# A change to a kernel

A Trainium2 kernel in Tile. Each change is traced through the code before it is run; then its result is given, and at the end why.

## The inputs

From the reference program:

~~~python
D_MODEL = 1024
BATCH = 1
SEQ = 256
DEPTH = 2
MEM_LEN = 256
DA_HEADS = 8
DA_HEAD_DIM = 64
DA_V_DIM = 2 * DA_HEAD_DIM
DA_WIDTH = DA_HEADS * DA_V_DIM
QK_WIDTH = DA_HEADS * 2 * DA_HEAD_DIM
LAMBDA_INIT_SCALE = 0.1
CONV_WIDTH = 512
CONV_K = 3
MEM_HEADS = 4
MEM_HEAD_DIM = 128
MEM_WIDTH = MEM_HEADS * MEM_HEAD_DIM
N_BRANCH = 3
ROPE_THETA = 10000.0
Q_BLOCK = 128
N_EXPERTS = 16
N_GROUPS = 4
EXPERTS_PER_GROUP = N_EXPERTS // N_GROUPS
TOP_K = 2
D_FF_EXPERT = 512
EXPERT_BLOCK = 128
LN_EPS = 1e-5
RMS_EPS = 1e-5
DEEPNORM_ALPHA = (2 * DEPTH) ** 0.25
DEEPNORM_BETA = (8 * DEPTH) ** -0.25
IN_SIZES = (QK_WIDTH, QK_WIDTH, DA_WIDTH, CONV_WIDTH, CONV_WIDTH, CONV_WIDTH, MEM_WIDTH, N_BRANCH * D_MODEL)
IN_COLS = sum(IN_SIZES)
IN_SPLITS = tuple(sum(IN_SIZES[:i + 1]) for i in range(len(IN_SIZES) - 1))
kernel_name = 'hybrid_diffattn_shortconv_memxattn_grouped_moe'
~~~

The reference program's inputs, by name, type and shape:

~~~text
x: float32 [1, 256, 1024]
mem: float32 [1, 256, 1024]
positions: int32 [1, 256]
w_in: float32 [2, 1024, 8192]
lambda_q1: float32 [2, 64]
lambda_k1: float32 [2, 64]
lambda_q2: float32 [2, 64]
lambda_k2: float32 [2, 64]
diff_subln_g: float32 [2, 128]
conv_w: float32 [2, 3, 512]
w_mem_kv: float32 [2, 1024, 1024]
w_br_attn: float32 [2, 1024, 1024]
w_br_conv: float32 [2, 512, 1024]
w_br_mem: float32 [2, 512, 1024]
w_out: float32 [2, 1024, 1024]
ln1_g: float32 [2, 1024]
ln1_b: float32 [2, 1024]
ln2_g: float32 [2, 1024]
ln2_b: float32 [2, 1024]
w_router: float32 [1024, 16]
router_bias: float32 [16]
w_exp_gate: float32 [2, 16, 1024, 512]
w_exp_up: float32 [2, 16, 1024, 512]
w_exp_down: float32 [2, 16, 512, 1024]
~~~

## The kernel

This version passes the check below.

~~~python
import math
from contextlib import ExitStack, nullcontext
import numpy as np
import concourse.bass as bass
import concourse.tile as tile
from concourse import mybir
from concourse.bass import ds
from concourse._compat import with_exitstack
F32 = mybir.dt.float32
F32R = mybir.dt.float32r
BF = mybir.dt.bfloat16
I32 = mybir.dt.int32
AF = mybir.ActivationFunctionType
OP = mybir.AluOpType
AX = mybir.AxisListType
PE = mybir.EngineType.PE
D = 1024
S = 256
DEPTH = 2
H = 8
KD = D // 128
E = 16
EG = 4
CAP = 64
FF = 512
ALPHA = (2 * DEPTH) ** 0.25
EPS = 1e-5
NEG = -1.0e30
LAM = [0.8 - 0.6 * math.exp(-0.3 * l) for l in range(DEPTH)]
TWO_PI = 2.0 * math.pi
C1 = 6.28125
C2 = float(np.float32(math.floor((TWO_PI - C1) * 2 ** 20) / 2 ** 20))
C3 = float(np.float32(TWO_PI - C1 - C2))
MAGIC = 12582912.0
REV = (0, 0, 0, 1)
WARM = 20
WARM2 = 0
FILL = 20700
NU = 5
BETWEEN = 3
AHEAD = 8
MORE = 3
STEADY = 9
HL_BUFS = 6
S_BUFS = 12
X_BUFS = 3
L_BUFS = 15
@with_exitstack
def trunk(ctx: ExitStack, tc: tile.TileContext, x, mem, positions, w_in, lq1, lk1, lq2, lk2, subln, conv_w,
          w_kv, w_ba, w_bc, w_bm, w_out, ln1_g, ln1_b, ln2_g, ln2_b, w_router, r_bias, w_eg, w_eu, w_ed,
          cst, out):
    nc = tc.nc
    const = ctx.enter_context(tc.tile_pool(name="const", bufs=1))
    sb = ctx.enter_context(tc.tile_pool(name="sb", bufs=1))
    ps = ctx.enter_context(tc.tile_pool(name="ps", bufs=1, space=bass.MemoryType.PSUM))
    ctx.enter_context(tc.manual_schedule(engines={PE}))
    def bank(shape, tag="g", dtype=F32):
        return ps.tile(shape, dtype, name="ps_" + tag, tag=tag, bufs=4)
    def big(shape, dtype, name):
        return sb.tile(shape, dtype, name=name, tag="L", bufs=L_BUFS)
    def small(shape, dtype, name):
        return sb.tile(shape, dtype, name=name, tag="S", bufs=S_BUFS)
    def other(shape, dtype, name):
        return sb.tile(shape, dtype, name=name, tag="X", bufs=X_BUFS)
    def row_bcast(src, n):
        return bass.AP(tensor=src.tensor, offset=src.offset, ap=[[0, 128], [1, n]])
    def ws(w, c0):
        return [((slice(0, 8),), w[:, c0:c0 + 256].rearrange("(k p) n -> p k n", p=128))], (8, 256)
    def mv(w, r0, c0):
        return [((slice(0, 4),), w[r0:r0 + 512, c0:c0 + 512].rearrange("(k p) n -> p k n", p=128))], (4, 512)
    def proj_tiles(w, p):
        return [([((slice(0, 4),), w[2 * p + i].rearrange("(p k) n -> p k n", p=128)[:, h * 4:h * 4 + 4, :])], (4, 512))
                for h in range(2) for i in range(2)]
    def down_tiles(w, p):
        return [([((slice(0, 2),), w[2 * p + i].rearrange("(p k) n -> p k n", p=128)[:, h * 2:h * 2 + 2, :])], (2, 1024))
                for h in range(2) for i in range(2)]
    def rows(w, r0):
        return [((slice(0, 2),), w[r0:r0 + 256, :].rearrange("(k p) n -> p k n", p=128))], (2, 1024)
    plan = []
    def plan_mem(l):
        plan.extend([ws(w_kv[l], 0), ws(w_kv[l], 256), mv(w_kv[l], 0, 512), mv(w_kv[l], 512, 512)])
    for l in range(DEPTH):
        wi = w_in[l]
        plan_mem(l)
        for p in range(4):
            plan += [ws(wi, p * 256), ws(wi, 1024 + p * 256)]
            if p % 2 == 0:
                c = 2048 + (p // 2) * 512
                plan += [mv(wi, 0, c), mv(wi, 512, c)]
        plan += [ws(wi, 4608), ws(wi, 4864)]
        for j in range(2):
            plan += [ws(wi, 4096 + j * 256), ws(wi, 3584 + j * 256), ws(wi, 3072 + j * 256)]
        for j in range(4):
            c = j * 256
            plan += [ws(wi, 5120 + i * 1024 + c) for i in range(3)]
            if 0 < j < 3:
                plan.append(rows(w_out[l], c - 256))
            plan.append(ws(w_ba[l], c))
            plan.append(([((slice(0, 4),), w_bc[l][:, c:c + 256].rearrange("(k p) n -> p k n", p=128)),
                          ((slice(4, 8),), w_bm[l][:, c:c + 256].rearrange("(k p) n -> p k n", p=128))],
                         (8, 256)))
        plan += [rows(w_out[l], 512), rows(w_out[l], 768)]
        plan += proj_tiles(w_eg[l], 0) + proj_tiles(w_eu[l], 0)
        for p in range(E // 2):
            if p + 1 < E // 2:
                plan += proj_tiles(w_eg[l], p + 1)
            plan += down_tiles(w_ed[l], p)
            if p + 1 < E // 2:
                plan += proj_tiles(w_eu[l], p + 1)
    raws = {}
    state = {"fetched": 0, "taken": 0, "ahead": AHEAD}
    def fetch():
        i = state["fetched"]
        if i >= len(plan):
            return
        state["fetched"] = i + 1
        parts, (a, b) = plan[i][:2]
        t = sb.tile([128, a, b], F32, name="raw", tag="L", bufs=L_BUFS)
        for (sl,), src in parts:
            nc.sync.dma_start(t[:, sl, :], src)
        raws[i] = t
    def ahead(n=None):
        if n is not None:
            state["ahead"] = n
        while state["fetched"] < min(len(plan), state["taken"] + state["ahead"]):
            fetch()
    def after(ins):
        return tc.issue_after(ins.ins) if ins is not None else nullcontext()
    halves, ready = [], []
    def pump(n=1):
        while n > 0:
            if not halves:
                i = state["taken"]
                if i == len(plan):
                    return
                state["taken"] = i + 1
                raw = raws.pop(i)
                a, b = plan[i][1]
                for h in range(2):
                    if (a, b) == (8, 256):
                        halves.append((raw[:, :, h * 128:(h + 1) * 128], [128, 8, 128]))
                    else:
                        halves.append((raw[:, h * (a // 2):(h + 1) * (a // 2), :], [128, a // 2, b]))
            src, shape = halves.pop(0)
            hi = sb.tile(shape, F32R, name="hi", tag="hi", bufs=HL_BUFS)
            lo = sb.tile(shape, F32R, name="lo", tag="lo", bufs=HL_BUFS)
            with after(state.get("act")):
                nc.scalar.activation(hi, src, AF.Copy)
            with after(state.get("dve")):
                nc.vector.tensor_tensor(lo, src, hi.bitcast(F32), op=OP.subtract)
            ready.append((hi, lo))
            n -= 1
            if not halves:
                ahead()
    def whole():
        assert not halves and not ready
        i = state["taken"]
        state["taken"] = i + 1
        ahead()
        return raws.pop(i)
    def use():
        if not ready:
            pump()
        return ready.pop(0)
    def take():
        return use(), use()
    def split(hi, lo, src, scale=None):
        if scale is None:
            return (nc.scalar.activation(hi, src, AF.Copy),
                    nc.vector.tensor_tensor(lo, src, hi.bitcast(F32), op=OP.subtract))
        nc.scalar.activation(hi, src, AF.Copy, scale=scale)
        nc.vector.scalar_tensor_tensor(lo, src, scale, hi.bitcast(F32), op0=OP.mult, op1=OP.subtract)
    mm = nc.tensor.matmul
    def ws_block(dst, w, act, k0=0, n=8):
        (wh, wl), (ah, al) = w, act
        for k in range(n):
            mm(dst, wh[:, k0 + k, :], ah[:, k, :], start=(k == 0), stop=False)
            mm(dst, wh[:, k0 + k, :], al[:, k, :], start=False, stop=False)
        for k in range(n):
            mm(dst, wl[:, k0 + k, :], ah[:, k, :], start=False, stop=(k == n - 1))
    ones = const.tile([128, 128], F32, name="ones")
    jp = const.tile([128, 128], I32, name="jp")
    nc.gpsimd.iota(jp, pattern=[[1, 128]], base=0, channel_multiplier=-1)
    mts = {}
    def load_mem(l, eng):
        mt = big([128, 2, D], F32, "mt")
        for t in range(2):
            eng.dma_start(mt[:, t, :], mem[0, t * 128:(t + 1) * 128, :])
        mts[l] = mt
    load_mem(0, nc.sync)
    fetch()
    fetch()
    xt = big([128, 2, D], F32, "xt")
    for t in range(2):
        nc.sync.dma_start(xt[:, t, :], x[0, t * 128:(t + 1) * 128, :])
    ahead()
    posi = small([128, S], I32, "posi")
    nc.scalar.dma_start(posi, row_bcast(positions[0], S))
    cc = const.tile([128, 2], F32, name="cc")
    nc.scalar.dma_start(cc, cst)
    prow = small([62, 128], F32, "prow")
    r0 = 0
    for a, n in ((subln, DEPTH), (conv_w.rearrange("l i (b p) -> (l i b) p", p=128), 12 * DEPTH),
                 (ln1_g.rearrange("l (k p) -> (l k) p", p=128), KD * DEPTH),
                 (ln1_b.rearrange("l (k p) -> (l k) p", p=128), KD * DEPTH),
                 (lq1, 1), (lk1, 1), (lq2, 1), (lk2, 1)):
        src = a if n > 1 else bass.AP(tensor=a.tensor, offset=a.offset, ap=[[128, 1], [1, 128]])
        nc.gpsimd.dma_start(prow[r0:r0 + n, :], src)
        r0 += n
    wr_raw = small([128, KD, E], F32, "wr_raw")
    nc.gpsimd.dma_start(wr_raw, w_router.rearrange("(k p) e -> p k e", p=128))
    rb = const.tile([128, E], F32, name="rb")
    nc.gpsimd.dma_start(rb, row_bcast(r_bias, E))
    i64 = const.tile([128, CAP], F32, name="i64")
    nc.gpsimd.iota(i64, pattern=[[1, CAP]], base=1, channel_multiplier=0, allow_small_or_imprecise_dtypes=True)
    dec16 = const.tile([128, E], F32, name="dec16")
    nc.gpsimd.iota(dec16, pattern=[[-1, E]], base=E, channel_multiplier=0, allow_small_or_imprecise_dtypes=True)
    ident = const.tile([128, 128], F32, name="ident")
    nc.vector.tensor_scalar(ident, jp, 0.0, None, op0=OP.is_equal)
    identb = const.tile([128, 128], BF, name="identb")
    nc.vector.tensor_copy(identb, ident)
    before = const.tile([128, 128], BF, name="before")
    nc.vector.tensor_scalar(before, jp, 0.0, None, op0=OP.is_gt)
    cmask = const.tile([128, 128], F32, name="cmask")
    nc.vector.tensor_scalar(cmask, jp, 0.0, NEG, op0=OP.is_gt, op1=OP.mult)
    onesb = const.tile([128, 128], BF, name="onesb")
    nc.vector.memset(onesb, 1.0)
    nc.gpsimd.memset(ones, 1.0)
    mhalf = const.tile([128, 4], F32, name="mhalf")
    nc.gpsimd.memset(mhalf, -0.5)
    cmask2 = cmask[:, None, :].to_broadcast([128, 2, 128])
    def transposed(src):
        th, tl = big([128, KD, S], F32R, "th"), big([128, KD, S], F32R, "tl")
        for k in range(0, KD, 2):
            b = bank([128, 2, S])
            for a in range(2):
                for t in range(2):
                    nc.tensor.transpose(b[:, a, t * 128:(t + 1) * 128],
                                        src[:, t, (k + a) * 128:(k + a + 1) * 128], ident)
            state["last"] = split(th[:, k:k + 2, :], tl[:, k:k + 2, :], b)
        return th, tl
    def gain_shift(g, b):
        gb = big([128, 2, D], F32, "gb")
        nc.gpsimd.dma_start(gb[:, 0, :], row_bcast(g, D))
        nc.gpsimd.dma_start(gb[:, 1, :], row_bcast(b, D))
        return gb
    def rsqrt(v):
        nc.gpsimd.tensor_scalar(v, v, EPS, None, op0=OP.add)
        nc.gpsimd.tensor_tensor(v, v, mhalf[:, 0:1], op=OP.pow)
    def residual(xt, acc, st, t):
        sm = sb.tile([128, 2], F32, name="rsum", bufs=2)
        nm, rstd = st[:, 0, t:t + 1], st[:, 1, t:t + 1]
        for c in range(2):
            v = xt[:, t, c * 512:(c + 1) * 512]
            nc.vector.scalar_tensor_tensor(v, v, ALPHA, acc[c], op0=OP.mult, op1=OP.add, accum_out=sm[:, c:c + 1])
        nc.vector.tensor_scalar(nm, sm[:, 0:1], sm[:, 1:2], -1.0 / D, op0=OP.add, op1=OP.mult)
        sq = small([128, D], BF, "sqx")
        nc.scalar.activation(sq, xt[:, t, :], AF.Square, bias=nm, accum_out=rstd)
        nc.gpsimd.tensor_scalar(rstd, rstd, 1.0 / D, EPS, op0=OP.mult, op1=OP.add)
        nc.gpsimd.tensor_tensor(rstd, rstd, mhalf[:, 0:1], op=OP.pow)
    def normalise(dst, src, st, gb, t, step=D):
        nc.vector.scalar_tensor_tensor(dst[:, t, :], src[:, t, :], st[:, 0, t:t + 1], gb[:, 0, :],
                                       op0=OP.add, op1=OP.mult)
        for c in range(0, D, step):
            v, b = dst[:, t, c:c + step], gb[:, 1, c:c + step]
            nc.vector.scalar_tensor_tensor(v, v, st[:, 1, t:t + 1], b, op0=OP.mult, op1=OP.add)
    kv = {}
    def mem_units(l):
        act = mT.pop(l)
        km = [small([128, 2, S], F32, "km") for _ in range(2)]
        vm = [small([128, 512], F32, "vm") for _ in range(2)]
        kv[l] = km, vm
        for j in range(2):
            b = bank([128, 2, S])
            w = take()
            for i in range(2):
                ws_block(b[:, i, :], w[i], act)
                yield 2600
            nc.scalar.activation(km[j], b, AF.Copy)
        yield from mv_units(act, vm)
    def mv_units(act, dsts):
        ah, al = act
        b = [bank([128, 512]) for _ in range(2)]
        for i in range(2):
            w = take()
            for h in range(2):
                wh, wl = w[h]
                for a, ww in ((ah, wh), (al, wh), (ah, wl)):
                    for kk in range(2):
                        k = 4 * i + 2 * h + kk
                        for t in range(2):
                            mm(b[t], a[:, k, t * 128:(t + 1) * 128], ww[:, kk, :],
                               start=(k == 0 and a is ah and ww is wh),
                               stop=(k == KD - 1 and ww is wl))
                yield 2600
        for t in range(2):
            nc.scalar.activation(dsts[t], b[t], AF.Copy)
    mT = {0: transposed(mts.pop(0))}
    state["act"], state["dve"] = state["last"]
    units = mem_units(0)
    for _ in range(NU):
        next(units)
    state["act"] = state["dve"] = None
    xT = transposed(xt)
    for _ in units:
        pass
    posf = small([128, S], F32, "posf")
    nc.vector.tensor_copy(posf, posi)
    ang = small([128, S], F32, "ang")
    nc.vector.tensor_scalar(ang, posf, cc[:, 0:1], None, op0=OP.mult)
    rope = {}
    for name, quarter in (("sin", 0.0), ("cos", 0.25)):
        n = small([128, S], F32, "n")
        nc.vector.tensor_scalar(n, ang, 1.0 / TWO_PI, quarter, op0=OP.mult, op1=OP.add)
        nc.vector.tensor_scalar(n, n, MAGIC, None, op0=OP.add)
        nc.vector.tensor_scalar(n, n, MAGIC, None, op0=OP.subtract)
        r = small([128, S], F32, "r")
        nc.vector.scalar_tensor_tensor(r, n, -C1, ang, op0=OP.mult, op1=OP.add)
        nc.vector.scalar_tensor_tensor(r, n, -C2, r, op0=OP.mult, op1=OP.add)
        nc.vector.scalar_tensor_tensor(r, n, -C3, r, op0=OP.mult, op1=OP.add)
        if quarter:
            nc.vector.tensor_scalar(r, r, math.pi / 2, None, op0=OP.add)
        nc.vector.tensor_scalar(n, r, math.pi, -TWO_PI, op0=OP.is_gt, op1=OP.mult)
        nc.vector.tensor_add(r, r, n)
        nc.vector.tensor_scalar(n, r, -math.pi, TWO_PI, op0=OP.is_lt, op1=OP.mult)
        nc.vector.tensor_add(r, r, n)
        nc.vector.tensor_scalar(r, r, 3.1415925, -3.1415925, op0=OP.min, op1=OP.max)
        tab = const.tile([128, S], F32, name=name)
        if quarter:
            nc.scalar.activation(tab, r, AF.Sin)
        else:
            nc.scalar.activation(tab, r, AF.Sin, scale=cc[:, 1:2])
        rope[name] = tab
    cosb = rope["cos"][:, None, :].to_broadcast([128, 2, S])
    sinb = rope["sin"][:, None, :].to_broadcast([128, 2, S])
    par, wr = {}, []
    def columns():
        b = bank([128, 62])
        nc.tensor.transpose(b, prow, ident[0:62, 0:62])
        pcol = const.tile([128, 62], F32, name="pcol")
        nc.vector.tensor_copy(pcol, b)
        lpr = const.tile([128, 2], F32, name="lpr")
        nc.vector.tensor_mul(lpr, pcol[:, 58:62:2], pcol[:, 59:62:2])
        par["cw"] = pcol[:, 2:26].rearrange("p (l i b) -> p l i b", l=DEPTH, i=3)
        gcol = pcol[:, 26:58].rearrange("p (a l k) -> p a l k", a=2, l=DEPTH)
        wbs = small([128, 2, DEPTH, E], F32, "wbs")
        for l in range(DEPTH):
            wg, wb = const.tile([128, KD, E], F32, name=f"wr{l}"), small([128, KD, E], F32, "wb")
            nc.vector.tensor_mul(wg, wr_raw, gcol[:, 0, l, :, None].to_broadcast([128, KD, E]))
            nc.vector.tensor_mul(wb, wr_raw, gcol[:, 1, l, :, None].to_broadcast([128, KD, E]))
            for i, w in enumerate((wg, wb)):
                nc.vector.tensor_reduce(wbs[:, i, l, :], w.rearrange("p k e -> p e k"), axis=AX.X, op=OP.add)
            wr.append(wg)
        par["subs"] = const.tile([128, DEPTH], F32, name="subs")
        for l in range(DEPTH):
            nc.vector.tensor_scalar(par["subs"][:, l:l + 1], pcol[:, l:l + 1], 1.0 - LAM[l], None, op0=OP.mult)
        return lpr, wbs
    def sums(lpr, wbs):
        lexp = const.tile([128, 2, DEPTH], F32, name="lexp")
        for l in range(DEPTH):
            b = bank([128, 2])
            mm(b, ones[64 * l:64 * l + 64, :], lpr[64 * l:64 * l + 64, :], start=True, stop=True)
            nc.scalar.activation(lexp[:, :, l], b, AF.Exp)
        nlam = par["nlam"] = const.tile([128, DEPTH], F32, name="nlam")
        nc.vector.tensor_sub(nlam, lexp[:, 1, :], lexp[:, 0, :])
        for l in range(DEPTH):
            nc.vector.tensor_scalar(nlam[:, l:l + 1], nlam[:, l:l + 1], -LAM[l], None, op0=OP.add)
        b = bank([128, 2, DEPTH, E])
        mm(b, ones, wbs, start=True, stop=True)
        wsum = par["wsum"] = const.tile([128, DEPTH, E], F32, name="wsum")
        nc.scalar.activation(wsum, b[:, 0], AF.Copy)
        bw = par["bw"] = const.tile([128, DEPTH, E], F32, name="bw")
        nc.vector.tensor_tensor(bw, b[:, 1], rb[:, None, :].to_broadcast([128, DEPTH, E]), op=OP.add)
    def proj(l, xT, qk, vt, br, late2):
        def one():
            b = bank([128, 2, S])
            w = take()
            for i in range(2):
                ws_block(b[:, i, :], w[i], xT)
                yield 2600
            return b
        for p in range(4):
            for nm in ("q", "k"):
                b = yield from one()
                sw = other([128, 2, S], F32, "sw")
                for o in (0, 64):
                    nc.scalar.activation(sw[o:o + 32], b[o + 32:o + 64], AF.Copy)
                    nc.scalar.activation(sw[o + 32:o + 64], b[o:o + 32], AF.Copy)
                r = small([128, 2, S], F32, nm)
                nc.vector.tensor_mul(r, b, cosb)
                nc.vector.tensor_mul(sw, sw, sinb)
                nc.vector.tensor_add(r, r, sw)
                qk[p, nm] = r
            if p % 2 == 0:
                c = (p // 2) * 512
                yield from mv_units(xT, [vt[:, t, c:c + 512] for t in range(2)])
                qk[p // 2, "v"] = True
        qm = [small([128, 2, S], F32, "qm") for _ in range(2)]
        for j in range(2):
            b = yield from one()
            nc.scalar.activation(qm[j], b, AF.Copy)
        br["qm"] = qm
        for j in range(2):
            b = yield from one()
            cu = small([128, 2, S], F32, "cu")
            nc.scalar.activation(cu, b, AF.Copy)
            b = yield from one()
            z = small([128, 2, S], F32, "z")
            nc.vector.tensor_mul(z, b, cu)
            y = small([128, 2, S], F32, "y")
            for i in range(2):
                c = [par["cw"][:, l, tap, 2 * j + i:2 * j + i + 1] for tap in range(3)]
                nc.vector.tensor_scalar(y[:, i, :], z[:, i, :], c[2], None, op0=OP.mult)
                for sh, w in ((1, c[1]), (2, c[0])):
                    nc.vector.scalar_tensor_tensor(y[:, i, sh:], z[:, i, :S - sh], w, y[:, i, sh:],
                                                   op0=OP.mult, op1=OP.add)
            b = yield from one()
            nc.vector.tensor_mul(y, b, y)
            late2()
            ych, ycl = br["c"]
            split(ych[:, 2 * j:2 * j + 2, :], ycl[:, 2 * j:2 * j + 2, :], y)
    def softmax_parts(b, width, scale, n=2):
        st = sb.tile([128, 3, 2], F32, name="smm", bufs=4)
        nc.vector.tensor_reduce(st[:, 0, :n], b, axis=AX.X, op=OP.max)
        nc.vector.tensor_scalar(st[:, 0, :n], st[:, 0, :n], -scale, None, op0=OP.mult)
        p = small([128, n, width], F32, "p")
        for c in range(n):
            nc.scalar.activation(p[:, c, :], b[:, c, :], AF.Exp, scale=scale, bias=st[:, 0, c:c + 1],
                                 accum_out=st[:, 1, c:c + 1])
        nc.vector.reciprocal(st[:, 2, :n], st[:, 1, :n])
        return p, st[:, 2, :]
    def attention(l, p, qk, vt, yT, fill, values):
        q, k = qk.pop((p, "q")), qk.pop((p, "k"))
        probs = {}
        segs = ((0, 128), (128, 384))
        for h in range(2):
            st = sb.tile([128, 3, 2, 2], F32, name="sm", bufs=4)
            bs = [bank([128, 384], "acc") for _ in range(2)]
            for qb in range(2):
                for c in range(2):
                    r = slice(64 * c, 64 * c + 64)
                    mm(bs[c][:, segs[qb][0]:segs[qb][1]], q[r, h, qb * 128:(qb + 1) * 128],
                       k[r, h, 0:128 * (qb + 1)], start=True, stop=True)
            pr = []
            for c in range(2):
                d = bs[c].rearrange("p (a b) -> p a b", b=128)[:, 0:3:2, :]
                nc.vector.tensor_add(d, d, cmask2)
                for qb in range(2):
                    nc.vector.tensor_reduce(st[:, 0, c, qb:qb + 1], bs[c][:, segs[qb][0]:segs[qb][1]],
                                            axis=AX.X, op=OP.max)
            nc.vector.tensor_scalar(st[:, 0], st[:, 0], -0.125, None, op0=OP.mult)
            for c in range(2):
                e = small([128, 384], F32, "p")
                for qb in range(2):
                    sl = slice(*segs[qb])
                    nc.scalar.activation(e[:, sl], bs[c][:, sl], AF.Exp, scale=0.125,
                                         bias=st[:, 0, c, qb:qb + 1], accum_out=st[:, 1, c, qb:qb + 1])
                pr.append(e)
            nc.vector.reciprocal(st[:, 2], st[:, 1])
            nc.vector.tensor_scalar(st[:, 2, 1], st[:, 2, 1], par["nlam"][:, l:l + 1], None, op0=OP.mult)
            for qb in range(2):
                sl = slice(*segs[qb])
                nc.vector.tensor_scalar(pr[1][:, sl], pr[1][:, sl], st[:, 2, 1, qb:qb + 1], None, op0=OP.mult)
                nc.vector.scalar_tensor_tensor(pr[0][:, sl], pr[0][:, sl], st[:, 2, 0, qb:qb + 1], pr[1][:, sl],
                                               op0=OP.mult, op1=OP.add)
            probs[h] = pr[0]
        fill(6000)
        aT = []
        for h in range(2):
            b = bank([128, 3, 128], "acc")
            for i in range(3):
                nc.tensor.transpose(b[:, i, :], probs[h][:, i * 128:(i + 1) * 128], ident)
            a = small([128, 3, 128], F32, "aT")
            nc.scalar.activation(a, b, AF.Copy)
            aT.append(a)
        fill(2600)
        values(p // 2)
        o = bank([128, 2, 2, 128], "acc")
        for h in range(2):
            c = (2 * p + h) * 128
            a = aT[h]
            mm(o[:, h, 0, :], a[:, 0, :], vt[:, 0, c:c + 128], start=True, stop=True)
            mm(o[:, h, 1, :], a[:, 1, :], vt[:, 0, c:c + 128], start=True, stop=False)
            mm(o[:, h, 1, :], a[:, 2, :], vt[:, 1, c:c + 128], start=False, stop=True)
        sq = small([128, 128], F32, "sq")
        ss = sb.tile([128, 2, 2], F32, name="ss", bufs=2)
        for h in range(2):
            for qb in range(2):
                nc.scalar.activation(sq, o[:, h, qb, :], AF.Square, scale=128.0 ** -0.5,
                                     accum_out=ss[:, h, qb:qb + 1])
        ss4 = ss.rearrange("p a b -> p (a b)")
        nc.gpsimd.tensor_scalar(ss4, ss4, EPS, None, op0=OP.add)
        nc.gpsimd.tensor_tensor(ss4, ss4, mhalf, op=OP.pow)
        on = small([128, 2, 2, 128], F32, "on")
        nc.vector.tensor_mul(on, o, ss[:, :, :, None].to_broadcast([128, 2, 2, 128]))
        fill(2600)
        b = bank([128, 2, S], "acc")
        for h in range(2):
            for qb in range(2):
                nc.tensor.transpose(b[:, h, qb * 128:(qb + 1) * 128], on[:, h, qb, :], ident)
        split(yT[0][:, 2 * p:2 * p + 2, :], yT[1][:, 2 * p:2 * p + 2, :], b, par["subs"][:, l:l + 1])
    def mem_attention(l, br, fill, late2):
        km, vm = kv.pop(l)
        qm = br["qm"]
        for h0 in (0, 2):
            probs = []
            for h in (h0, h0 + 1):
                b = bank([128, 2, S], "acc")
                for qb in range(2):
                    mm(b[:, qb, :], qm[h // 2][:, h % 2, qb * 128:(qb + 1) * 128], km[h // 2][:, h % 2, :], start=True, stop=True)
                pr, rc = softmax_parts(b, S, 128.0 ** -0.5)
                for qb in range(2):
                    nc.vector.tensor_scalar(pr[:, qb, :], pr[:, qb, :], rc[:, qb:qb + 1], None, op0=OP.mult)
                probs.append(pr)
            fill(5200)
            pT = []
            for i in range(2):
                b = bank([128, 2, S], "acc")
                for qb in range(2):
                    for m in range(2):
                        nc.tensor.transpose(b[:, m, qb * 128:(qb + 1) * 128],
                                            probs[i][:, qb, m * 128:(m + 1) * 128], ident)
                a = small([128, 2, S], F32, "pT")
                nc.scalar.activation(a, b, AF.Copy)
                pT.append(a)
            fill(2600)
            b = bank([128, 2, S], "acc")
            for i in range(2):
                h = h0 + i
                for m in range(2):
                    mm(b[:, i, :], vm[m][:, h * 128:(h + 1) * 128], pT[i][:, m, :], start=(m == 0), stop=(m == 1))
            late2()
            ymh, yml = br["m"]
            split(ymh[:, h0:h0 + 2, :], yml[:, h0:h0 + 2, :], b)
    def mixers(l, xT, done):
        qk, br = {}, {}
        vt = big([128, 2, D], F32, "vt")
        yT = []
        def late():
            yT.extend([big([128, KD, S], F32R, "yh"), big([128, KD, S], F32R, "yl")])
        def late2():
            if "c" in br:
                return
            ch, cl = big([128, KD, S], F32R, "ch"), big([128, KD, S], F32R, "cl")
            br["c"] = ch[:, 0:4, :], cl[:, 0:4, :]
            br["m"] = ch[:, 4:8, :], cl[:, 4:8, :]
        gen = proj(l, xT, qk, vt, br, late2)
        def fill(ns):
            while ns > 0:
                try:
                    ns -= next(gen)
                except StopIteration:
                    return
        def values(i):
            while (i, "v") not in qk:
                next(gen)
        for p in range(4):
            if not par:
                fill(5000)
                args = columns()
                fill(5000)
                sums(*args)
            while (p, "k") not in qk:
                next(gen)
            fill(2600)
            if p == 0:
                late()
            attention(l, p, qk, vt, yT, fill, values)
        while "qm" not in br:
            next(gen)
        mem_attention(l, br, fill, late2)
        for _ in gen:
            pass
        acc = None
        def out_proj(j):
            nonlocal acc
            if acc is None:
                acc = [[bank([128, 512], "acc") for _ in range(2)] for _ in range(2)]
            js = j if isinstance(j, tuple) else (j,)
            steps = []
            for j in js:
                w = take()
                m = ms[j]
                steps += [(j, i, a, ww) for i in range(2)
                          for a, ww in ((m[0], w[i][0]), (m[1], w[i][0]), (m[0], w[i][1]))]
            n = len(steps)
            for g in (range(2),) if len(js) == 1 else ((0,), (1,)):
                for s, (j, i, a, ww) in enumerate(steps):
                    for t in g:
                        for c in range(2):
                            mm(acc[t][c], a[:, i, t * 128:(t + 1) * 128], ww[:, 0, c * 512:(c + 1) * 512],
                               start=(j == 0 and s == 0), stop=(j == 3 and s == n - 1))
                    if len(js) > 1 and s == (n - 1, BETWEEN)[g[0]]:
                        done(g[0] and 2, acc)
                if len(js) > 1 and g[0]:
                    done(1, acc)
        ms = []
        for j in range(4):
            tg = []
            for i in range(3):
                b = bank([128, 2, S])
                w = take()
                for h in range(2):
                    ws_block(b[:, h, :], w[h], xT)
                t = small([128, 2, S], F32, "tg")
                nc.scalar.activation(t, b, AF.Tanh, scale=0.5)
                tg.append(t)
            if 0 < j < 3:
                out_proj(j - 1)
            prods = [bank([128, 2, S])]
            w = take()
            for h in range(2):
                ws_block(prods[0][:, h, :], w[h], yT)
            w = take()
            for i, k0 in ((0, 0), (1, 4)):
                b = bank([128, 2, S])
                for h in range(2):
                    ws_block(b[:, h, :], w[h], br["c" if i == 0 else "m"], k0, 4)
                prods.append(b)
            for i in range(3):
                nc.vector.scalar_tensor_tensor(tg[i], tg[i], 1.0, prods[i], op0=OP.add, op1=OP.mult)
                if i:
                    nc.vector.tensor_add(tg[0], tg[0], tg[i])
            mh = small([128, 2, S], F32R, "mh")
            ml = small([128, 2, S], F32R, "ml")
            split(mh, ml, tg[0], 0.5)
            ms.append((mh, ml))
        ahead(AHEAD + MORE)
        out_proj((2, 3))
        return acc
    def turn(xt, t, copies):
        rT = []
        for k in range(0, KD, 4):
            b = bank([128, 4, 128])
            for i in range(4):
                nc.tensor.transpose(b[:, i, :], xt[:, t, (k + i) * 128:(k + i + 1) * 128], ident)
            r = other([128, 4, 128], F32, "rT")
            if copies[k // 4]:
                nc.vector.tensor_copy(r, b)
            else:
                nc.scalar.activation(r, b, AF.Copy)
            rT.append(r)
        return rT
    def scores(l, rT, lt, t):
        b = bank([E, 128])
        for k in range(KD):
            mm(b, wr[l][:, k, :], rT[k // 4][:, k % 4, :], start=(k == 0), stop=(k == KD - 1))
        return nc.scalar.activation(lt[:, t * 128:(t + 1) * 128], b, AF.Copy)
    def route(l, lt, st):
        def rt(shape, name, dtype=F32):
            return sb.tile(shape, dtype, name=name)
        nm, rstd = st[:, 0, :], st[:, 1, :]
        b2 = bank([128, 2, E])
        for t in range(2):
            nc.tensor.transpose(b2[:, t, :], lt[:, t * 128:(t + 1) * 128], ident[0:E, 0:E])
        warm(WARM)
        sh = [128, 2, E]
        v = nc.vector
        lg, l2, key, asb, gw = rt(sh, "lg"), rt(sh, "l2"), rt(sh, "key"), rt(sh, "asb", BF), rt(sh, "gw")
        og = rt([128, 2, 4], "og")
        mx = rt([128, 6, 2], "mx")
        col = lambda i, t: mx[:, i, t:t + 1]
        T = range(2)
        for t in T:
            v.scalar_tensor_tensor(lg[:, t], par["wsum"][:, l, :], nm[:, t:t + 1], b2[:, t, :], op0=OP.mult, op1=OP.add)
        for t in T:
            v.scalar_tensor_tensor(lg[:, t], lg[:, t], rstd[:, t:t + 1], par["bw"][:, l, :], op0=OP.mult, op1=OP.add)
        oh = [rt(sh, f"oh{i}") for i in range(2)]
        def first_of_max(src, i, dst):
            v.tensor_reduce(mx[:, i, :], src, axis=AX.X, op=OP.max)
            for t in T:
                v.scalar_tensor_tensor(key[:, t], src[:, t], col(i, t), dec16, op0=OP.is_equal, op1=OP.mult)
            v.tensor_reduce(mx[:, 2 + i, :], key, axis=AX.X, op=OP.max)
            for t in T:
                v.tensor_scalar(dst[:, t], key[:, t], col(2 + i, t), None, op0=OP.is_equal)
        first_of_max(lg, 0, oh[0])
        v.tensor_reduce(og.rearrange("p t g -> p (t g)"), oh[0].rearrange("p t (g e) -> p (t g) e", g=4),
                        axis=AX.X, op=OP.max)
        v.scalar_tensor_tensor(l2, oh[0], NEG, lg, op0=OP.mult, op1=OP.add)
        v.tensor_scalar(og, og, 1.0, -NEG, op0=OP.subtract, op1=OP.mult)
        v.tensor_tensor(l2.rearrange("p t (g e) -> p (t g) e", g=4), l2.rearrange("p t (g e) -> p (t g) e", g=4),
                        og.rearrange("p t g -> p (t g)")[:, :, None].to_broadcast([128, 8, 4]), op=OP.add)
        first_of_max(l2, 1, oh[1])
        v.tensor_add(asb, oh[0], oh[1])
        b = bank([128, 3, E])
        mm(b[:, 0, :], before, asb[:, 0, :], start=True, stop=True)
        mm(b[:, 1, :], onesb, asb[:, 0, :], start=True, stop=False)
        mm(b[:, 1, :], before, asb[:, 1, :], start=False, stop=True)
        mm(b[:, 2, :], onesb, asb[:, 0, :], start=True, stop=False)
        mm(b[:, 2, :], onesb, asb[:, 1, :], start=False, stop=True)
        slot = rt(sh, "slot")
        v.scalar_tensor_tensor(slot, b[:, 0:2, :], 1.0, asb, op0=OP.add, op1=OP.mult)
        warm(WARM2)
        yield slot
        cnti = rt([128, 1], "cnti", I32)
        v.tensor_reduce(cnti, b[:, 2, :], axis=AX.X, op=OP.max)
        g = nc.gpsimd
        w2, w1 = mx[:, 4, :], mx[:, 5, :]
        g.tensor_tensor(w2, mx[:, 1, :], mx[:, 0, :], op=OP.subtract)
        nc.scalar.activation(w2, w2, AF.Exp)
        g.tensor_scalar(w1, w2, 1.0, None, op0=OP.add)
        v.reciprocal(w1, w1)
        g.tensor_tensor(w2, w2, w1, op=OP.mult)
        gx, rem = rt(sh, "gx"), rt(sh, "rem")
        g.tensor_tensor(gw, oh[0], w1[:, :, None].to_broadcast(sh), op=OP.mult)
        g.tensor_tensor(rem, oh[1], w2[:, :, None].to_broadcast(sh), op=OP.mult)
        g.tensor_tensor(gw, gw, rem, op=OP.add)
        gp = rt([128, 2, E, 3], "gp", BF)
        g.tensor_copy(gp[:, :, :, 0], gw)
        g.tensor_tensor(rem, gw, gp[:, :, :, 0], op=OP.subtract)
        g.tensor_copy(gp[:, :, :, 1], rem)
        g.tensor_tensor(rem, rem, gp[:, :, :, 1], op=OP.subtract)
        g.tensor_copy(gp[:, :, :, 2], rem)
        g.tensor_scalar(gx, slot, CAP + 0.5, 1.0 / ALPHA, op0=OP.is_ge, op1=OP.mult)
        g.tensor_tensor(gx, gx, gw, op=OP.mult)
        yield gx, gp, cnti
    def overflow(l, xt, gx):
        xf = big([128, KD, S], F32, "xf")
        for k in range(0, KD, 2):
            b = bank([128, 2, S])
            for a in range(2):
                for t in range(2):
                    nc.tensor.transpose(b[:, a, t * 128:(t + 1) * 128],
                                        xt[:, t, (k + a) * 128:(k + a + 1) * 128], ident)
            nc.vector.tensor_copy(xf[:, k:k + 2, :], b)
        with tc.For_i(0, E, 1) as e:
            pr = []
            for w in (w_eg[l], w_eu[l]):
                b = [bank([128, FF]) for _ in range(2)]
                for k in range(KD):
                    wt = other([128, FF], F32, "wt")
                    nc.sync.dma_start(wt, w[ds(e, 1), k * 128:(k + 1) * 128, :].rearrange("o p n -> p (o n)"))
                    for t in range(2):
                        mm(b[t], xf[:, k, t * 128:(t + 1) * 128], wt, start=(k == 0), stop=(k == KD - 1))
                pr.append(b)
            hs = []
            for t in range(2):
                hx = other([128, FF], F32, "hx")
                nc.scalar.activation(hx, pr[0][t], AF.Silu)
                nc.vector.tensor_mul(hx, pr[1][t], hx)
                hs.append(hx)
            hT = big([128, 4, S], F32, "hTx")
            for t in range(2):
                b = bank([128, 4, 128])
                for f in range(4):
                    nc.tensor.transpose(b[:, f, :], hs[t][:, f * 128:(f + 1) * 128], ident)
                nc.vector.tensor_copy(hT[:, :, t * 128:(t + 1) * 128], b)
            for c in range(2):
                b = [bank([128, 512]) for _ in range(2)]
                for f in range(4):
                    wt = other([128, 512], F32, "wt")
                    nc.sync.dma_start(wt, w_ed[l][ds(e, 1), f * 128:(f + 1) * 128, c * 512:(c + 1) * 512]
                                      .rearrange("o p n -> p (o n)"))
                    for t in range(2):
                        mm(b[t], hT[:, f, t * 128:(t + 1) * 128], wt, start=(f == 0), stop=(f == 3))
                for t in range(2):
                    v = xt[:, t, c * 512:(c + 1) * 512]
                    nc.vector.scalar_tensor_tensor(v, b[t], gx[:, t, ds(e, 1)], v, op0=OP.mult, op1=OP.add)
    def warm(n):
        if n:
            b = bank([128, 4, 128])
            for _ in range(n):
                for i in range(4):
                    mm(b[:, i, :], identb, onesb, start=True, stop=True)
    def moe(l, xt, lt, st, gb):
        routing = route(l, lt, st)
        slot = next(routing)
        xh, xl = big([128, 2, D], F32R, "xh"), big([128, 2, D], F32R, "xl")
        def turned(a, t):
            return a[:, t, :].rearrange("q (k p) -> q p k", k=KD)
        for t in range(2):
            normalise(xt, xt, st, gb, t)
            nc.scalar.activation(turned(xh, t), xt[:, t, :], AF.Copy)
            nc.vector.tensor_tensor(turned(xl, t), xt[:, t, :], turned(xh, t).bitcast(F32), op=OP.subtract)
        PF, XG, CT, GS = {}, {}, {}, {}
        def places(g):
            pf = small([128, 2, EG, CAP], F32R, "pf")
            ins = nc.vector.tensor_tensor(pf, i64[:, None, None, :].to_broadcast([128, 2, EG, CAP]),
                                          slot[:, :, g * EG:(g + 1) * EG, None].to_broadcast([128, 2, EG, CAP]),
                                          op=OP.is_equal)
            if g == 0:
                state["dve"] = ins
            PF[g] = pf
        def gather(g):
            xg = XG[g] = big([128, KD, EG * CAP], F32, "xg")
            pf = PF[g]
            for k in range(0, KD, 2):
                b = bank([128, 2, EG * CAP])
                for a in range(2):
                    yield
                    for i, xs in enumerate((xh, xl)):
                        for t in range(2):
                            mm(b[:, a], xs[:, t, (k + a) * 128:(k + a + 1) * 128], pf[:, t],
                               start=(i == 0 and t == 0), stop=(i == 1 and t == 1))
                if k % 4:
                    nc.vector.tensor_copy(xg[:, k:k + 2], b)
                else:
                    nc.scalar.activation(xg[:, k:k + 2], b, AF.Copy)
        def scatter_maps(g):
            pd = small([128, 2, 2, 2 * CAP], BF, "pd")
            nc.scalar.activation(pd, PF[g].bitcast(F32).rearrange("p t (i e) s -> p t i (e s)", i=2), AF.Copy)
            yield
            b = bank([128, 2, 2, 4])
            for i in range(2):
                for t in range(2):
                    e = g * EG + 2 * i
                    mm(b[:, i, :, 0:3], pd[:, t, i], gp[:, t, e:e + 2, :], start=(t == 0), stop=(t == 1))
            gs = sb.tile([128, 2], F32, name="gs", bufs=2)
            for j in range(2):
                r = slice(j * CAP, (j + 1) * CAP)
                nc.vector.tensor_reduce(gs[r], b[r, :, j, 0:3], axis=AX.X, op=OP.add)
            GS[g] = gs
            yield
            b = bank([128, 2, S])
            for i in range(2):
                for t in range(2):
                    mm(b[:, i, t * 128:(t + 1) * 128], pd[:, t, i], identb, start=True, stop=True)
            CT[g] = small([128, 2, S], F32R, "ct")
            nc.scalar.activation(CT[g], b, AF.Copy)
        def group(g):
            places(g)
            yield from gather(g)
            yield from scatter_maps(g)
            yield
        state["ahead"] = STEADY
        prep = group(0)
        next(prep)
        gx, gp, cnti = next(routing)
        next(routing, None)
        for _ in range(KD):
            next(prep)
        acc = [[bank([128, 512], "acc") for _ in range(2)] for _ in range(2)]
        state["act"] = state["dve"] = None
        both = (slice(0, CAP), slice(CAP, 2 * CAP))
        def project(p, mid=None):
            b = bank([128, FF])
            xg, c = XG[p // 2], (p % 2) * 2 * CAP
            for h in range(2):
                w = whole(), whole()
                for kk in range(4):
                    k = 4 * h + kk
                    for i in range(2):
                        mm(b[both[i]], xg[:, k, c + i * CAP:c + (i + 1) * CAP], w[i][:, kk, :],
                           start=(k == 0), stop=(k == KD - 1))
                if h == 0 and mid:
                    mid()
            return b
        def silu(b):
            r = small([128, FF], F32, "gate")
            nc.scalar.activation(r, b, AF.Silu)
            return r
        def gated(p, u, g):
            h = small([128, 4, 128], F32, "h")
            nc.vector.scalar_tensor_tensor(h.rearrange("q f p -> q p f"), u.rearrange("q (p f) -> q p f", f=4),
                                           GS[p // 2][:, p % 2:p % 2 + 1], g.rearrange("q (p f) -> q p f", f=4),
                                           op0=OP.mult, op1=OP.mult)
            return h
        def hidden(h):
            b = bank([128, 4, 128])
            for f in range(4):
                nc.tensor.transpose(b[:, f, :], h[:, f, :], ident)
            hT = small([128, 4, 128], F32, "hT")
            nc.scalar.activation(hT[:, 0:2], b[:, 0:2], AF.Copy)
            nc.vector.tensor_copy(hT[:, 2:4], b[:, 2:4])
            return hT
        def down(h):
            bs = [bank([128, 512]) for _ in range(2)]
            for j in range(2):
                w = whole(), whole()
                for c in range(2):
                    for f in range(2):
                        for i in range(2):
                            mm(bs[c][both[i]], h[:, 2 * j + f, both[i]], w[i][:, f, c * 512:(c + 1) * 512],
                               start=(j == 0 and f == 0), stop=(j == 1 and f == 1))
            ys = []
            for b in bs:
                yh, yl = small([128, 512], F32R, "yh"), small([128, 512], F32R, "yl")
                split(yh, yl, b)
                ys.append((yh, yl))
            return ys
        def combine(p, ys, cs=(0, 1)):
            ct = CT[p // 2]
            for t in range(2):
                for c in cs:
                    for i in range(2):
                        mm(acc[t][c], ct[:, p % 2, t * 128:(t + 1) * 128], ys[c][i],
                           start=(p == 0 and i == 0), stop=(p == E // 2 - 1 and i == 1))
        def steps(n):
            for _ in range(n):
                next(prep, None)
        last = E // 2 - 1
        g = silu(project(0))
        for _ in prep:
            pass
        u = project(0)
        pend = None
        for p in range(last + 1):
            h = gated(p, u, g)
            if p % 2 == 0 and p // 2 + 1 < E // EG:
                prep = group(p // 2 + 1)
            if p == last - 1:
                xt = big([128, 2, D], F32, "xt")
                for t in range(2):
                    nc.vector.tensor_tensor(xt[:, t, :], turned(xl, t).bitcast(F32), turned(xh, t).bitcast(F32),
                                            op=OP.add)
                if l + 1 < DEPTH:
                    load_mem(l + 1, nc.gpsimd)
            hT = []
            if p < last:
                steps(4)
                g = silu(project(p + 1, lambda: hT.append(hidden(h))))
            else:
                if l + 1 < DEPTH:
                    mT[l + 1] = transposed(mts.pop(l + 1))
                hT.append(hidden(h))
            if pend is not None:
                combine(*pend)
            steps(4)
            pend = p, down(hT[0])
            steps(4)
            if p < last:
                u = project(p + 1)
            else:
                most = nc.values_load(cnti[0:1, 0:1], min_val=0, max_val=S)
                with tc.If(most > CAP):
                    overflow(l, xt, gx)
        for c in range(2):
            combine(*pend, (c,))
        return xt, acc
    for l in range(DEPTH):
        gb, rT, st = [], [], sb.tile([128, 2, 2], F32, name="lnst", bufs=2)
        lt = small([E, S], F32, "lt")
        def done(t, acc):
            if t == 0:
                gb.append(gain_shift(ln1_g[l], ln1_b[l]))
            if t == 2:
                rT.append(turn(xt, 0, REV[0:2]))
                return
            residual(xt, acc[t], st, t)
            if t == 1:
                scores(l, rT[0], lt, 0)
                rT.append(turn(xt, 1, REV[2:4]))
                state["act"] = scores(l, rT[1], lt, 1)
        mixers(l, xT, done)
        xt, acc = moe(l, xt, lt, st, gb[0])
        last = l + 1 == DEPTH
        gb, st = gain_shift(ln2_g[l], ln2_b[l]), sb.tile([128, 2, 2], F32, name="lnst", bufs=2)
        for t in range(2):
            residual(xt, acc[t], st, t)
        src, xt = xt, big([128, 2, D], F32, "xt")
        for t in range(2):
            normalise(xt, src, st, gb, t, 512 if last else D)
            if last:
                for c in range(2):
                    sl = slice(c * 512, (c + 1) * 512)
                    (nc.sync, nc.scalar)[c].dma_start(out[0, t * 128:(t + 1) * 128, sl], xt[:, t, sl])
        if not last:
            units = mem_units(l + 1)
            ns = 0
            while ns < FILL:
                ns += next(units)
            xT = transposed(xt)
            for _ in units:
                pass
_INS = ['x', 'mem', 'positions', 'w_in', 'lambda_q1', 'lambda_k1', 'lambda_q2', 'lambda_k2', 'diff_subln_g',
        'conv_w', 'w_mem_kv', 'w_br_attn', 'w_br_conv', 'w_br_mem', 'w_out', 'ln1_g', 'ln1_b', 'ln2_g', 'ln2_b',
        'w_router', 'router_bias', 'w_exp_gate', 'w_exp_up', 'w_exp_down']
def _consts():
    inv = (10000.0 ** (-np.arange(0, 64, 2, dtype=np.float64) / 64)).astype(np.float32)
    sign = np.where((np.arange(128) // 32) % 2 == 0, -1.0, 1.0).astype(np.float32)
    return np.stack([np.tile(inv, 4), sign], axis=1)
def kernel(**inputs):
    import concourse.bacc as bacc
    from concourse.bass_utils import run_bass_kernel_spmd
    nc = bacc.Bacc("TRN2", target_bir_lowering=False, num_devices=1)
    arrays, args = {}, []
    for name in _INS:
        a = np.ascontiguousarray(inputs[name])
        arrays["in_" + name] = a
        args.append(nc.dram_tensor("in_" + name, a.shape, mybir.dt.from_np(a.dtype), kind="ExternalInput").ap())
    arrays["consts"] = _consts()
    args.append(nc.dram_tensor("consts", arrays["consts"].shape, F32, kind="ExternalInput").ap())
    args.append(nc.dram_tensor("out_0", (1, S, D), F32, kind="ExternalOutput").ap())
    with tile.TileContext(nc) as tc:
        trunk(tc, *args)
    r = run_bass_kernel_spmd(nc, [arrays], core_ids=[0])
    return r.results[0]["out_0"]
~~~

## The check

Each version is built for the chip and then run in the instruction-level simulator with its race detector on. The run must end, and the outputs must be finite and agree with the reference within bounds. A version can fail by a data race, a semaphore race, a deadlock, NaN or inf, wrong values, a read of memory that it has not written, or a refusal by the build. The simulator fills memory that was never written with NaN and refuses most reads of bytes that still belong to an earlier tile. Tile gives a tile its slot at its first write; tiles of one tag take their slots in the order in which the code first writes them, while other ready work may be reordered; a deadlock over slots is found when the kernel is built.

## Change 1, to the kernel above

~~~diff
--- before.py
+++ after.py
@@ -38,13 +38,12 @@
 FILL = 20700
 NU = 5
 BETWEEN = 3
-AHEAD = 8
-MORE = 3
-STEADY = 9
-HL_BUFS = 6
+AHEAD = 7
+LATE = 15
+STEADY = 15
 S_BUFS = 12
 X_BUFS = 3
-L_BUFS = 15
+L_BUFS = 19
 @with_exitstack
 def trunk(ctx: ExitStack, tc: tile.TileContext, x, mem, positions, w_in, lq1, lk1, lq2, lk2, subln, conv_w,
           w_kv, w_ba, w_bc, w_bm, w_out, ln1_g, ln1_b, ln2_g, ln2_b, w_router, r_bias, w_eg, w_eu, w_ed,
@@ -142,8 +141,8 @@
                     else:
                         halves.append((raw[:, h * (a // 2):(h + 1) * (a // 2), :], [128, a // 2, b]))
             src, shape = halves.pop(0)
-            hi = sb.tile(shape, F32R, name="hi", tag="hi", bufs=HL_BUFS)
-            lo = sb.tile(shape, F32R, name="lo", tag="lo", bufs=HL_BUFS)
+            both = sb.tile([128, 2] + shape[1:], F32R, name="hl", tag="L", bufs=L_BUFS)
+            hi, lo = both[:, 0], both[:, 1]
             with after(state.get("act")):
                 nc.scalar.activation(hi, src, AF.Copy)
             with after(state.get("dve")):
@@ -625,7 +624,7 @@
             ml = small([128, 2, S], F32R, "ml")
             split(mh, ml, tg[0], 0.5)
             ms.append((mh, ml))
-        ahead(AHEAD + MORE)
+        ahead(LATE)
         out_proj((2, 3))
         return acc
     def turn(xt, t, copies):
@@ -782,7 +781,7 @@
                 state["dve"] = ins
             PF[g] = pf
         def gather(g):
-            xg = XG[g] = big([128, KD, EG * CAP], F32, "xg")
+            xg = XG[g] = sb.tile([128, KD, EG * CAP], F32, name="xg", tag="G", bufs=2)
             pf = PF[g]
             for k in range(0, KD, 2):
                 b = bank([128, 2, EG * CAP])
~~~

### Trace

1. The hunks, in order.
   - Constants: `AHEAD` 8→7, `MORE` replaced by `LATE = 15`, `STEADY` 9→15, `HL_BUFS` removed, `L_BUFS` 15→19.
   - `pump`: the separate tags "hi" and "lo" (6 slots each) disappear. One tile `both`, `[128, 2] + shape[1:]`, tag "L", holds both halves, with `hi, lo = both[:, 0], both[:, 1]`.
   - `mixers`: `ahead(AHEAD + MORE)` (11) becomes `ahead(LATE)` (15).
   - `gather`: `xg` moves from tag "L" to a new tag "G" with 2 slots.

2. Shapes and space. Halves are `[128, 8, 128]`, `[128, a//2, b]` with (4,512) giving `[128,2,512]`, or `[128,1,1024]`. All are 1024 fp32, so `both` is 2×4096 = 8192 bytes per partition, the same as a raw tile. Old: L 15×8192 = 122880, hi and lo 12×4096 = 49152, sum 172032. New: L 19×8192 = 155648, G 2×8×256×4 = 16384, sum 172032. The total is identical, so space does not refuse it.

3. Are the new operands legal? `both[:, 0]` has the shape the old `hi` had, contiguous, F32R. `hi.bitcast(F32)` and the PE slices `wh[:, k0 + k, :]` index the same dims. `nc.scalar.activation(hi, …)` writes one half and `tensor_tensor(lo, …)` the other, both before any matmul reads them. No unwritten byte is read here.

4. Tag G. `XG[g]` is used by `project` for p = 2g and 2g+1. `group(p // 2 + 1)` opens at even p, when only group p//2 is still needed; group p//2−1 had its last `project` before. Two slots are enough.

5. Tag L now carries raws, `both` tiles, and the large activations. Their slots go in code order of first write, and PE is under `manual_schedule(engines={PE})`, so its matmuls keep the order of the code. The question is whether some first write finds 19 tiles that all have a later use depending on it.

6. Start of layer 0. `mt`, two raws, `xt`, then `ahead()` up to 7 raws: 9. `transposed` adds `th`, `tl`: 11, and `mt` dies: 10. The first `take()` adds two `both` tiles: 12. When the second half is split, raw 0 dies and `ahead()` fetches raw 7. That holds at 12. `transposed(xt)` adds two: 14. It fits.

7. A middle trip, in `mixers` for layer 0. Live: `xt`, `th`, `tl`, `vt`, `yh`, `yl`, `ch`, `cl` at most, 8 tiles. Raws: 7 (current plus 6 after `state["taken"] = i + 1`). Two `both` tiles: 17 of 19. Each `take()` is followed by matmuls on those two tiles, so they go free without help. This closes for layer 0.

8. A count to reconcile in the passing code: 7 activations (without `vt`) plus 9 raws in layer 1 would be 16 against 15 slots. There the "hi"/"lo" tags had 6 slots of their own, so ACT and DVE could split up to three further raws without any L slot and so release them. That relief is what the `pump` hunk removes: a split now needs an L slot itself, behind every earlier L tile.

9. End of `mixers`, layer 0: `ahead(LATE)` then `out_proj((2, 3))`. At that point `th`, `tl`, `vt`, `yh`, `yl`, `ch`, `cl` have no later use in the code. `xt` has: `done` calls `residual(xt, acc[t], st, t)`. The plan still holds all the expert tiles, so `ahead(15)` really fetches to `taken + 15`: 15 raws. Live: 16.

10. The trips by hand. For `js = (2, 3)` the loop calls `take()` for both j before any matmul.
    - j=2, first half: taken+1, 15 raws including the current one, `both0`: 1+15+1 = 17.
    - j=2, second half: `both1`: 18. The raw dies (17) and `ahead()` fetches one more: 18, that is `xt`, 15 raws, 2 `both`.
    - j=3, first half: taken+1, current raw plus 14 others = 15. `both2`: 1+15+3 = 19.
    - j=3, second half: `both3` would be the 20th of 19.

11. Can one of the 19 be released without `both3`?
    - The current raw waits for its second half to be copied, and that copy writes `both3`.
    - The 14 other raws are expert weights taken by `whole()` and read in `project` and `down`, later on PE.
    - `xt` waits for `residual`, which needs `acc`, whose groups stop at `j == 3 and s == n - 1`.
    - `both0` and `both1` are read again for t=1: `for g in ((0,), (1,))` runs every step of t=0, those of j=3 among them, before t=1. The last j=3 steps at i=1 read `w[1]`, which is `both3`.
    - `both2` is read by j=3 in both passes, the second of which follows the `both3` matmuls of t=0.
    None can go free, so the cycle is closed: `both3` waits for a slot, and every slot waits for `both3`.

12. Could reordering help? Other engines may pull ready work forward, but every releasing access above is either on PE behind a `both3` matmul or depends on one. The old code had 11 raws + `xt` = 12 of 15 here, with the four splits in hi/lo slots.

13. Remaining places. In `moe`: 15 raws, `xt`, `gb`, `xh`, `xl` = 19, exactly full. In `overflow` of layer 0: 15 raws, `xt`, the next layer's `th`, `tl` = 18, `xf` 19, `hTx` 20, a second overrun, also traced when the kernel is built. In layer 1 `state["ahead"]` is still 15, and 15 raws with `xt`, `th`, `tl`, `vt`, `yh` already make 20. These come later.

14. Weighing. Space, shapes and write-before-read are sound. The first fault met is in `out_proj((2, 3))` of layer 0, where 20 L tiles must coexist in 19 slots, certain on every schedule because PE order is fixed. A slot deadlock found at the build is expected.

Verdict before the run: it deadlocks (chance of passing: 5 in 100).

### Result

The version deadlocked.

~~~text
DeadlockException: Deadlock detected!
Tile hl_3349 (needed by I-3350, InstActivation from kernel.py::147) is waiting for a slot of tag 'L' of pool 'sb' (bufs=19); all of that tag's slots are held by hl_3338, hl_3341, hl_3346, raw_2960, raw_3028, raw_3087, raw_3146, raw_3205, raw_3261, raw_3322, raw_3324, raw_3326, raw_3328, raw_3330, raw_3332, raw_3334, raw_3336, raw_3344, xt_76.
If the tiles on a line above must be live at the same time, raise bufs= for their tag or give some of them another tag.
  line 983, in kernel: with tile.TileContext(nc) as tc:
~~~

## Trying a fix

Steps 10 and 11 found it: hl_3349 is `both3`; hl_3338, hl_3341 and hl_3346 are `both0` to `both2`, and fifteen raws with xt_76 fill bufs=19. `LATE` must leave four splits room. `STEADY` overruns in `overflow` and in layer 1, step 13, so it shrinks and is reset.

~~~diff
--- before.py
+++ after.py
@@ -40,6 +40,6 @@
 BETWEEN = 3
 AHEAD = 7
-LATE = 15
-STEADY = 15
+LATE = 14
+STEADY = 13
 S_BUFS = 12
 X_BUFS = 3
@@ -955,4 +955,5 @@
                     (nc.sync, nc.scalar)[c].dma_start(out[0, t * 128:(t + 1) * 128, sl], xt[:, t, sl])
         if not last:
+            state["ahead"] = AHEAD
             units = mem_units(l + 1)
             ns = 0
~~~

In `out_proj((2, 3))` 14 raws, four `both` tiles and `xt` make exactly 19. The `overflow` of layer 0 then holds 13 raws, `xt`, `th`, `tl`, `xf` and `hTx`: 18. Layer 1 drains from 13 raws to 7 before `vt` and `yh` come, peaking near 17. Space is unchanged. The risk is a tile missed in the exact count, or an unseen wait inside the `If`; both look small. Chance of passing: 88 in 100.

The patched version passed the check.

The run confirms that the patched version builds and agrees with the reference in the simulator; it was not run on a chip. The patch cures the cycle, and gives up prefetch depth: 14 and 13 raws for 15, and 7 from `mem_units(l + 1)` until the `ahead(LATE)` of layer 1. The `STEADY` cut and the reset were not tested alone. By count, `STEADY = 14` fills `overflow` to 19; with the patch's 13, `mem_units(l + 1)` reaches 18 (13 raws, `xt`, `th`, `tl` and two `both` tiles), above the forecast's "near 17".

## Why change 1 failed

The rule comes from the code and the message: a tile with tag "L" needs one of `bufs=19` slots, and a slot returns only after its tile's last use. All tiles that must outlive a first write have to fit beside it. Before the change the splits had "hi" and "lo" slots of their own, so no split waited for an L slot.

On a chip. The build stops while the instructions are being ordered, so no program exists and nothing reaches a chip.

The trace in hindsight. The forecast of a slot deadlock at the build was right, and steps 10 and 11 decided it.

One sentence of step 12 is too wide: it says that every releasing access is on PE behind a `both3` matmul or depends on one. The current raw is released by the copies into `both3` on ACT and DVE, which wait for the slot itself, as step 11 says. The conclusion is unchanged.

The later overruns of step 13 were not run on the failing version. By count they are likely: 15 raws, `xt`, `th`, `tl`, `xf` and `hTx` make 20. In the patched version the count is 18 in `overflow` and, after `state["ahead"] = AHEAD`, 8 + 7 + 2 = 17 in the layer 1 mixers.

To carry over. When staging tiles move into the tag that also holds a deep prefetch, count that tag at the point where several takes precede the first matmul: the prefetched raws, live activations and staged halves that cannot be released before the last half is written, together with that half, must not exceed the slots. Repeat the count wherever the prefetch depth carries over into a later phase.
